# A change to a kernel

A Trainium2 kernel in raw Bass. Each change is traced through the code before it is run; then its result is given, and at the end why.

## The inputs

From the reference program:

~~~python
D_MODEL = 2048
BATCH = 1
SEQ = 256
DEPTH = 1
N_HEADS = 16
HEAD_DIM = 64
N_KV = 4
HEADS_PER_KV = N_HEADS // N_KV
ATTN_WIDTH = N_HEADS * HEAD_DIM
KV_WIDTH = N_KV * HEAD_DIM
N_NSA_BRANCHES = 3
CMP_BLOCK = 32
CMP_STRIDE = 16
CMP_HIDDEN = 4 * HEAD_DIM
SEL_BLOCK = 64
N_SEL = 16
N_FORCED_LOCAL = 2
WINDOW = 512
Q_CHUNK = 32
FORCE_BONUS = 1e4
NEG_INF = -1e30
ROPE_THETA = 500000.0
ROPE_DIM = HEAD_DIM // 4
HEAD_OUT_WIDTH = D_MODEL // N_HEADS
MAX_POS_OFFSET = 1024
POOL_WINDOWS = (2, 4, 8, 16)
POOL_GROUPS = 4
POOL_WIDTH = 1024
POOL_GROUP_WIDTH = POOL_WIDTH // POOL_GROUPS
POOL_OUT_WIDTH = D_MODEL // POOL_GROUPS
N_MERGE_BRANCHES = 2
IN_SPLITS = (ATTN_WIDTH, KV_WIDTH, KV_WIDTH, KV_WIDTH, KV_WIDTH, KV_WIDTH, KV_WIDTH,
             N_HEADS * N_NSA_BRANCHES, POOL_WIDTH, N_MERGE_BRANCHES * D_MODEL)
IN_WIDTH = ATTN_WIDTH + 6 * KV_WIDTH + N_HEADS * N_NSA_BRANCHES + POOL_WIDTH + N_MERGE_BRANCHES * D_MODEL
N_EXPERT_GROUPS = 4
TOP_K_EXPERTS = 2
def setup_inputs(seed=0):
    out = dict(first_inputs(seed))
    for name, value in second_inputs(seed + 1).items():
        if name != "x":
            out[name + "_2"] = value
    return out
def setup_inputs(seed=0):
    import zlib
    import numpy as np
    out = dict(_drawn_inputs(seed))
    spreads = {}
    factors = {'q_norm_g': 4.662,
     'k_norm_cmp_g': 5.221,
     'k_norm_slc_g': 3.815,
     'k_norm_swa_g': 5.253,
     'cmp_pos_emb_k': 8.0,
     'cmp_pos_emb_v': 4.656,
     'b_router_group': 3.125,
     'a_b_r_2': 8.0,
     'a_b_i_2': 8.0,
     'b_norm_g_2': 4.221,
     'b_subln_g_2': 3.05,
     'b_router_expert': 8.0}
    for name, (base, spread) in spreads.items():
        noise = np.random.default_rng([zlib.crc32(name.encode()), seed]).standard_normal(out[name].shape)
        drawn = base * np.exp(spread * noise) if base else spread * noise
        out[name] = __import__('jax').numpy.asarray(drawn.astype(out[name].dtype))
    for name, factor in factors.items():
        out[name] = (out[name] * factor).astype(out[name].dtype)
    return out
~~~

## The kernel

This version passes the check below. Parts that the changes do not touch are left out, as marked.

~~~python
from contextlib import ExitStack
import numpy as np
import concourse.bass as bass
from concourse import mybir
F32 = mybir.dt.float32
F32R = mybir.dt.float32r
BF16 = mybir.dt.bfloat16
I32 = mybir.dt.int32
ALU = mybir.AluOpType
ACT = mybir.ActivationFunctionType
AX = mybir.AxisListType
ds = bass.ds
P = 128
# ... lines 14 to 18 left out
ALL, QT = slice(0, TB), slice(0, S)
TOK = slice(META, TB)
HEADS, HD, NKV = 16, 64, 4
HPK = HEADS // NKV
KVW = NKV * HD
NB = 3
CMP_BLOCK, CMP_STRIDE = 32, 16
NCMP = (S - CMP_BLOCK) // CMP_STRIDE + 1
CMP_HID = 4 * HD
ATTN_W = HEADS * HD
# ... lines 29 to 43 left out
THETA, ROPE = 500000.0, HD // 4
# ... lines 45 to 74 left out
def const_parts():
    k, m = np.arange(P)[:, None], np.arange(P)[None, :]
    same = (k // HD) == (m // HD)
    rot = np.where(same & (m % HD < ROPE // 2) & (k == m + ROPE // 2), -1.0, 0.0) \
        + np.where(same & (m % HD >= ROPE // 2) & (m % HD < ROPE) & (k == m - ROPE // 2), 1.0, 0.0)
    d = np.arange(P) % HD
    freq = np.float32(THETA) ** (-(2 * (d % (ROPE // 2))).astype(np.float32) / np.float32(ROPE))
    t = np.arange(P)[:, None] + P * np.arange(2)[None, :]
    return [
        ("ident", np.eye(P)), ("hones", same), ("rot", rot),
        ("dup0", k == m % HD), ("dup1", k == HD + m % HD),
# ... lines 86 to 89 left out
def mask_parts():
# ... lines 91 to 93 left out
    return [("ident16", np.eye(P)), ("causal", np.where(k <= q, 0.0, NEG)),
# ... lines 95 to 103 left out
for _n, _w in [("g_attn", KT), ("g_ffn", KT), ("g_a", KT), ("g_mlp0", KT), ("g_kv", KT), ("g_b", KT),
               ("g_mlp1", KT), ("g_final", KT), ("pool_scale", KT), ("conv_w", CONV * RT), ("conv_b", RT),
               ("b_r", RT), ("b_i", RT), ("lam", RT), ("g_q", 1), ("g_kc", 1), ("g_ks", 1), ("g_kw", 1),
               ("g_sub", 2), ("pos_k", 16), ("pos_v", 16), ("w2k", 2 * P), ("w2v", 2 * HD),
# ... lines 108 to 122 left out
def mixer_moe_rnn_attention(nc, A, out):
    with ExitStack() as ctx:
        def at(name, shape, word, dt=F32):
            n = int(np.prod(shape[1:])) // (2 if dt == BF16 else 1)
            end = -(-(word + n) // 8) * 8
            assert end <= (nc.sbuf_usable_end - FIRST_BYTE) // 4, (name, end)
            return nc.alloc_sbuf_tensor_at(name, shape, dt, offset=FIRST_BYTE + 4 * word), end
# ... lines 130 to 139 left out
        sqsum, w = at("sqsum", [P, TB], w)
        zb, w = at("zb", [P, 2, 2, TB], w)
        small, WORK = at("small", [P, 24], w)
        eps, invt, g_q8, sub_eps = small[:, 0:1], small[:, 2:4], small[:, 4:5], small[:, 1:2]
        def par(name, a=0, b=None):
            o, n = PARAM[name]
            return aux[:, o + a:o + (n if b is None else b)]
        def col(name, kt):
            return aux[:, ds(PARAM[name][0] + kt, 1)]
        ident, hones, rot = par("ident"), par("hones"), par("rot")
        dup = [par("dup0"), par("dup1")]
        ident16, causal16, cmp16 = maskb[:, 0:P], maskb[:, P:2 * P], maskb[:, 2 * P:288]
        gh1, w = at("gh1", [P, KT, S], WORK, F32R)
        gl1, w_pb = at("gl1", [P, KT, S], w, F32R)
        pb, w_ym = at("pb", [P, KT, S], w_pb)
        ym, w = at("ym", [P, KT, S], w_ym)
        qT, w_og = at("qT", [P, 8, S], w)
        og, w_wh = at("og", [HD, HPK, S], w_og)
        wh, w_kd = at("wh", [HD, HEADS, P], w_wh)
        kdup, w = at("kdup", [P, 2, NKV, S], w_kd)
        vtok, w_pr = at("vtok", [P, 2, 2, KVW], w)
        probs, w = at("probs", [P, HPK, 528], w_pr)
        pts, w = at("pts", [P, 2, 512], w)
        krope, w = at("krope", [P, 2, S], w)
        kcT, w = at("kcT", [P, NKV, NCMP], w)
        vcT, w = at("vcT", [NCMP, NKV, HD], w)
        gates, w = at("gates", [P, 2, HEADS, NB], w)
        stat, w = at("stat", [P, 64], w)
        xp, w = at("xp", [P, 2, 2, S], w_pr)
        xsq, w = at("xsq", [P, 2, S], w)
        xrt, w = at("xrt", [P, 2, S], w)
        xn, w = at("xn", [P, 2, S], w)
        xs, w = at("xs", [P, 2, S], w)
        ropec, w = at("ropec", [P, S], w_og)
        ropes, w = at("ropes", [P, S], w)
        chid, w = at("chid", [P, 2, 2, NKV * NCMP], w)
        ck, w = at("ck", [P, 4, NKV * NCMP], w)
        assert w <= w_wh
        wgate, _ = at("wgate", [P, KT, HEADS * NB], w_kd)
        angle, _ = at("angle", [P, 6, S], w_ym)
        posi, _ = at("posi", [P, S], w_ym + 6 * S, I32)
        mask32, _ = at("mask32", [P, 288], w_ym + 7 * S)
        xsqr, _ = at("xsqr", [P, KT, S], w_pb)
        cw1 = [at("cw1k", [P, KT, CMP_HID], w_pb)[0], at("cw1v", [P, KT, CMP_HID], w_ym)[0]]
        flat, _ = at("flat", [P, 2, KT, NKV, NCMP], w_wh)
        pw, _ = at("pw", [P, 3, 2, S], w_wh)
        ph, w = at("ph", [P, 8, S], w_ym, F32R)
        pl, w = at("pl", [P, 8, S], w, F32R)
        yh, w = at("yh", [P, KT, S], WORK, F32R)
# ... lines 189 to 246 left out
        psx = ctx.enter_context(nc.psum_tensor("psx", [P, 4, 512], F32))
# ... lines 248 to 266 left out
        chid_mm, chid_act, kc_mm, kc_sq, kc_ss, kc_rt, kc_n, kc_rot, kc_done = (
            sem(n) for n in ("chid_mm", "chid_act", "kc_mm", "kc_sq", "kc_ss", "kc_rt", "kc_n", "kc_rot", "kc_done"))
# ... lines 269 to 271 left out
        s_mm, s_max, s_exp, coef, p_scaled, pt_mm, pt_out, o_mm, o_out, ho_mm, ho_out = (
            sem(n) for n in ("s_mm", "s_max", "s_exp", "coef", "p_scaled", "pt_mm", "pt_out", "o_mm", "o_out",
# ... lines 274 to 292 left out
        def blocks_of(i):
            return [(b, 256 * b + P * k, k, P) for k in range(i + 1) for b in range(2)] + [(2, 512, 0, NCMP)]
        block = ctx.enter_context(nc.Block())
        @block.sync
        def _(sp):
# ... lines 298 to 352 left out
            for u in range(60):
# ... lines 354 to 356 left out
                if g is not None:
# ... lines 358 to 361 left out
                    for a, m, r0, r1 in BPIECES:
                        c = BOFF[a] + RBLK * m - BC[a]
                        sp.dma_start(band[r0 - P * a:r1 - P * a, :, c:c + RBLK],
                                     A["a_w_ri"][:, 4 * g + m, r0 - RBLK * m:r1 - RBLK * m, :].rearrange("j r c -> r j c"))\
# ... lines 366 to 383 left out
            for j, (pair, h) in enumerate(((0, 0), (1, 0), (0, 1), (1, 1))):
# ... lines 385 to 396 left out
        def _(pe):
            def unit(u, slot, half, nhalf, pair, rh, rl, mid=None, free=None, need=None):
                pe.wait_ge(lo_ready, u + 1)
                if half == 0 and free is not None:
# ... lines 401 to 403 left out
                c = [slice(0, P), slice(P, 2 * P)]
                for k in range(8):
                    kt = 8 * half + k
# ... lines 407 to 471 left out
            def spread(src, n):
# ... lines 473 to 476 left out
                for g in range(NKV):
# ... lines 478 to 498 left out
            def compress_out():
# ... lines 500 to 505 left out
                for g in range(NKV):
                    for kt in range(2):
                        m = pe.matmul(psx[0:NCMP, 2, HD * g:HD * g + HD],
                                      chid[:, 1, kt, NCMP * g:NCMP * g + NCMP],
                                      par("w2v", HD * kt, HD * kt + HD), start=kt == 0, stop=kt == 1)
                m.then_inc(kc_mm, 1)
            def compress_squares():
                pe.wait_ge(kc_sq, 1)
                pe.matmul(psx[:, 0, 0:60], hones, ck[:, 1, :], start=True, stop=True).then_inc(kc_ss, 1)
            def compress_rotate():
                pe.wait_ge(kc_n, 1)
                pe.matmul(psx[:, 1, 0:60], rot, ck[:, 2, :], start=True, stop=True).then_inc(kc_rot, 1)
# ... lines 518 to 540 left out
            for j in range(2):
# ... lines 542 to 545 left out
                for g in range(2):
                    pe.wait_ge(pooled_lo, 2 * j + g + 1)
                    for n in range(4):
# ... lines 549 to 552 left out
                        for kt in range(2):
                            t, c = 2 * POOL_ORDER[2 * j + g] + kt, slice(P * n, P * n + P)
                            pe.matmul(o, hw[:, 1 - g, kt, c], ph[:, t, :], start=kt == 0, stop=False)
                            pe.matmul(o, hw[:, 1 - g, kt, c], pl[:, t, :], start=False, stop=False)
                            m = pe.matmul(o, lw[:, 1 - g, kt, c], ph[:, t, :], start=False, stop=kt == 1)
                        if n % 2 == 1:
                            if g == 1 and n == 3:
                                m.then_inc(unit_done, 1)
                            else:
                                m.then_inc(wp_half, 1)
            def scores(g, i, r0):
                K = P * (i + 1)
                n = 2 * (2 * g + i) + r0 // 2
                if n == 0:
                    pe.wait_ge(mask_ready, 1)
                    pe.wait_ge(head_done, 6)
                    pe.wait_ge(kc_done, 2)
                    pe.wait_ge(aux_taken, 6)
                    pe.wait_ge(stat_rt, 1)
                if r0 == 2:
                    pe.wait_ge(s_exp, n)
                elif i == 0 and g > 0:
                    pe.wait_ge(pt_out, 8 * g)
                elif i == 1 and g > 0:
# ... lines 577 to 584 stand in the diff
                    q = qT[half, h // 2, P * i:P * i + P]
                    for b in range(2):
# ... lines 587 to 593 stand in the diff
            def turn(g, i, j):
                n = 8 * g + (3 if i else 0) + j
                b, c, _, K = blocks_of(i)[j]
                pe.wait_ge(p_scaled, 4 * (2 * g + i) + 4)
                if j >= 2:
                    pe.wait_ge(pt_out, n - 1)
                for r in range(HPK):
                    m = pe.transpose(psx[0:K, j % 2, P * r:P * r + P], probs[:, r, c:c + K], ident)
                m.then_inc(pt_mm, 1)
            def values(g, i, j):
                n = 8 * g + (3 if i else 0) + j
# ... lines 605 to 610 stand in the diff
                pe.wait_ge(o_out, 2 * g + 2)
                pe.wait_ge(wh_in, 16)
                pe.wait_ge(pt_out, 8 * g + (11 if g < 3 else 8))
                for r in range(HPK):
                    m = pe.matmul(psx[:, r // 2, 256 * (r % 2):256 * (r % 2) + 256], wh[:, HPK * g + r, :],
# ... lines 616 to 636 stand in the diff
                for j in range(8):
                    u = U0["merge"] + 8 * g + j
                    i, s = j // 4, 2 * (j % 4)
# ... lines 640 to 645 stand in the diff
            pairs_stage("wout", 8, 2, lambda kt: yh[:, kt, :], lambda kt: yl[:, kt, :], first=need_y,
                        mid=lambda: heads_out(NKV - 1))
            def stats(r, T, by_token=False):
                pe.wait_ge(sq_used, 8 * r + 2)
                m = pe.matmul(psx[:, 0, 0:T], ones[:, :], sqsum[:, 0:T], start=True, stop=True)
                if by_token:
                    for i in range(2):
                        m = pe.matmul(psx[:, 1, i:i + 1], sqsum[:, P * i:P * i + P], ones[:, 0:1], start=True, stop=True)
                m.then_inc(stat_mm, 1)
            def router():
                stats(1, S, True)
                pe.wait_ge(rg_ready, 1)
                for i in range(2):
                    for kt in range(KT):
                        m = pe.matmul(psx[:, 2, 32 * i:32 * i + 20], hT[:, kt, META + P * i:META + P * i + P],
                                      rg[:, kt, :], start=kt == 0, stop=kt == KT - 1)
                m.then_inc(rl_mm, 1)
            def turn_weights():
                pe.wait_ge(comb_done, 1)
                for i in range(2):
                    m = pe.transpose(psx[0:NEXP, 3, P * i:P * i + P], comb[:, i, :], ident)
                m.then_inc(comb_t, 1)
            def weights_out(n):
# ... lines 669 to 672 left out
                for e in range(8 * n, 8 * n + 8):
                    m = pe.matmul(psx[:, (e % 8) // 2, 256 * (e % 2):256 * (e % 2) + 256],
                                  par("ident")[0:NEXP, e:e + 1].to_broadcast([NEXP, P]), combT[:, :], start=True, stop=True)
# ... lines 676 to 697 left out
            def out_tiles(u, slot, h, l, lo_kt, nkt, banks, first, last):
                pe.wait_ge(lo_ready, u + 1)
                hw, lw = (x[:, slot, :].rearrange("p (kt n) -> p kt n", kt=nkt) for x in (high, low))
                for n in range(4):
                    for k in range(nkt):
                        kt, c = lo_kt + k, slice(P * n, P * n + P)
# ... lines 704 to 750 left out
            def turn_v(t):
# ... lines 752 to 754 left out
                for j in range(2):
                    for k, (t0, n) in enumerate(TILES2):
# ... lines 757 to 760 left out
            def scores2(a):
# ... lines 762 to 768 left out
                for i in range(2):
                    K = META + P + P * i
                    for c in range(2):
                        o = psx[:, 0, K * c:K * c + K] if i == 0 else psx[:, 1 + c, 0:K]
                        pe.matmul(o, q2[:, a % 2, c, P * i:P * i + P], kT2[:, 2 * a + c, 0:K], start=True, stop=False)
                        m = pe.matmul(o[:, K - P:K], ident16, causal16, start=False, stop=True)
# ... lines 775 to 784 left out
            def values2(a):
                pe.wait_ge(a_pt, a + 1)
                for f in range(2):
                    o = psx[:, 1, S * f:S * f + S]
                    c = slice(2 * P * a + P * f, 2 * P * a + P * f + P)
# ... lines 790 to 800 left out
            for u in range(48):
# ... lines 802 to 805 left out
                def mid():
# ... lines 807 to 810 left out
                    elif u >= 34:
# ... lines 812 to 823 left out
            for j, (pair, h) in enumerate(((0, 0), (1, 0), (0, 1), (1, 1))):
# ... lines 825 to 828 left out
                def mid():
# ... lines 830 to 832 left out
                    elif j == 1:
# ... lines 834 to 839 left out
        def _(act):
# ... lines 841 to 844 left out
            def hi_c(u):
                hi(u, u % SLOTS, u // SLOTS)
            act.dma_start(aux[:, :], A["aux"]).then_inc(aux_in, 16)
            act.wait_ge(aux_in, 16)
            for t in range(8):
# ... lines 850 to 854 left out
                if t == 3:
                    hi_c(0)
# ... lines 857 to 859 left out
            act.dma_start(posi[:, :], A["positions"].to_broadcast([P, S]))\
                .then_inc(pos_in, 16)
            hi_c(1)
# ... lines 863 to 873 left out
            def head_root(m):
# ... lines 875 to 877 left out
                act.activation(xrt[:, :, :].rearrange("p a t -> p (a t)"), psx[:, 0, :], ACT.Sqrt,
                               scale=1.0 / HD, bias=eps).then_inc(head_rt, 1)
# ... lines 880 to 895 left out
            def kc_take():
                act.wait_ge(kc_mm, 1)
                act.activation(ck[:, 0, :], psx[:, 1, 0:60], ACT.Copy)
                act.activation(ck[:, 1, :], psx[:, 1, 0:60], ACT.Square).then_inc(kc_sq, 1)
                act.activation(vcT[:, :, :].rearrange("n g d -> n (g d)"), psx[0:NCMP, 2, 0:NKV * HD], ACT.Copy)\
                    .then_inc(kc_done, 1)
            def kc_root():
                act.wait_ge(kc_ss, 1)
                act.activation(ck[:, 3, :], psx[:, 0, 0:60], ACT.Sqrt, scale=1.0 / HD, bias=eps).then_inc(kc_rt, 1)
# ... lines 905 to 918 left out
            after.setdefault(17, []).append(lambda: take_keys(0, 3))
            after.setdefault(20, []).extend([chid_silu, lambda: take_values(1, 4)])
            after.setdefault(21, []).append(lambda: take_keys(1, 5))
            after.setdefault(23, []).append(kc_take)
            after.setdefault(24, []).append(kc_root)
            for n, u in enumerate((24, 26, 27, 28)):
                after.setdefault(u, []).append(lambda n=n: pool_hi(n))
            for u in range(30):
                hi_c(u + 2)
                for f in after.get(u, []):
                    f()
            def exps(g, i, r0):
                n = 2 * (2 * g + i) + r0 // 2
                K = P * (i + 1)
                act.wait_ge(s_max, n + 1)
                if n >= 2:
                    act.wait_ge(pt_mm, 8 * g + (3 if i else 0))
                    act.wait_ge(coef, n - n % 2)
                for r in (r0, r0 + 1):
                    for b in range(2):
# ... lines 939 to 945 stand in the diff
            def take_turned(g, i, j):
                n = 8 * g + (3 if i else 0) + j
                K = blocks_of(i)[j][3]
                act.wait_ge(pt_mm, n + 1)
                if n >= 2:
                    act.wait_ge(o_mm, n - 1)
                act.activation(pts[0:K, n % 2, :], psx[0:K, j % 2, :], ACT.Copy).then_inc(pt_out, 1)
            def take_o(g, i):
                act.wait_ge(o_mm, 8 * g + (8 if i else 3))
                if g:
                    act.wait_ge(ho_mm, g)
                act.activation(og[:, :, P * i:P * i + P], psx[0:HD, 3, :].rearrange("p (r t) -> p r t", r=HPK), ACT.Copy)\
                    .then_inc(o_out, 1)
            def merge_tanh(b):
                act.wait_ge(acc_free, B0["merge"] + b + 1)
                o = zb[:, b % 2, :, 0:S] if b % 4 >= 2 else ym[:, 4 * (b // 4) + 2 * (b % 4):4 * (b // 4) + 2 * (b % 4) + 2, :]
                act.activation(o, zb[:, b % 2, :, 0:S], ACT.Tanh, scale=0.5).then_inc(merge_t, 1)
            act.wait_ge(unit_done, U0["merge"])
            for g in range(NKV):
                for j in range(8):
# ... lines 966 to 991 stand in the diff
                act.activation(yh[:, 2 * t:2 * t + 2, :], ym[:, 2 * t:2 * t + 2, :], ACT.Copy, scale=0.5)\
                    .then_inc(y_hi, 1)
            def hi_loop(u, i, per):
                act.wait_ge(raw_in[u % SLOTS], i * (4 * per) + 16 * (u // SLOTS) + 16)
                act.activation(high[:, u % SLOTS, :], raw[:, u % SLOTS, :], ACT.Copy).then_inc(hi_ready, 1)
            def resid_stage(name, r, per, split, gain, gh, tok, last=False, u_off=0, b_off=0):
                T = tok.stop - tok.start
                def body(i):
                    for pr in range(2):
                        for j in range(per):
                            k = U0[name] + u_off + pr * per + j + 2
                            if not (isinstance(i, int) and i * 2 * per + k >= NUNITS):
                                hi_loop(k, i, 2 * per)
                        act.wait_ge(acc_free, i * 2 + (B0[name] + b_off + pr + 1))
                        resid(i * 2 + pr, i * 2 + pr, pr, r, split, gain, gh, tok)
                with act.Fori(0, 3 if last else 4) as i:
                    body(i)
                if last:
                    body(3)
            def resid(t, n, pr, r, split, gain, gh, tok):
# ... lines 1012 to 1026 left out
            hi_c(U0["experts"] + 2)
            root(1, S, True)
            hi_c(U0["experts"] + 3)
# ... lines 1030 to 1049 left out
            hi_c(U0["a_in"] + 2)
# ... lines 1051 to 1053 left out
            def gates_rt(k):
                q = slice(2 * (k % 2), 2 * (k % 2) + 2)
# ... lines 1056 to 1077 left out
            for u in range(60):
                k = (u - 9) // 2
                if u:
                    hi_c(U0["a_in"] + u + 2)
# ... lines 1082 to 1096 left out
            def mlp(name, r, T, base, nxt, last=False):
                for c in range(4):
# ... lines 1099 to 1109 left out
                    if c == 0:
                        hi_c(U0[name] + 2)
# ... lines 1112 to 1120 left out
            def take_v(t):
                act.wait_ge(v_mm, t + 1)
                c = slice(256 * t, 256 * t + 256)
# ... lines 1124 to 1157 left out
            for u in range(48):
# ... lines 1159 to 1167 left out
                hi_c(U0["v"] + u + 2)
# ... lines 1169 to 1187 left out
            for j in range(4):
                if j == 0:
                    square2(DH - 2)
                hi_c(U0["o"] + j + 2)
# ... lines 1192 to 1195 left out
                elif j == 1:
# ... lines 1197 to 1203 left out
            def body(i):
                for pr in range(2):
                    for j in range(2):
                        hi_loop(U0["o"] + 4 + 2 * pr + j + 2, i, 4)
                    act.wait_ge(acc_free, i * 2 + (B0["o"] + 2 + pr + 1))
                    resid(i * 2 + (2 + pr), i * 2 + (2 + pr), pr, 5, 6, "g_mlp1", gh7, TOK)
            with act.Fori(0, 3) as i:
                body(i)
            mlp("mlp1", 5, S, NEXP + 32, (6, 2, 7, None, None, TOK), last=True)
            root(6, S)
        @block.vector
        def _(dve):
            chain = Chain(dve, chain_dve)
            link = chain.link
            def lo(u, slot):
                dve.wait_ge(hi_ready, u + 1)
                dve.tensor_tensor(low[:, slot, :], raw[:, slot, :], high[:, slot, :].bitcast(F32), ALU.subtract)\
                    .then_inc(lo_ready, 1)
            def lo_c(u):
                lo(u, u % SLOTS)
            def over2(ap):
                return ap.unsqueeze(1).to_broadcast([ap.shape[0], 2, ap.shape[-1]])
            dve.memset(small[:, 0:1], EPS)
            dve.memset(small[:, 1:2], SUB_EPS)
            dve.memset(ones[:, :], 1.0).then_inc(setup, 1)
            dve.wait_ge(aux_in, 16)
            def g_low(t, gain, gh, gl, tok, n):
                dve.wait_ge(g_hi, n)
                for k in range(2):
                    f = lambda x: x.rearrange("p a t -> p (a t)")
                    m = dve.scalar_tensor_tensor(f(gl[:, ds(t * 2 + k, 1), :]), f(hT[:, ds(t * 2 + k, 1), tok]),
                                                 col(gain, t * 2 + k), f(gh[:, ds(t * 2 + k, 1), :]).bitcast(F32),
                                                 ALU.mult, ALU.subtract)
                m.then_inc(g_lo, 1)
            for t in range(8):
                g_low(t, "g_attn", gh1, gl1, TOK, t + 1)
                if t == 3:
                    lo_c(0)
            lo_c(1)
            dve.wait_ge(x_squared, 1)
            dve.tensor_reduce(sqsum[:, 0:S], xsqr[:, :, :].rearrange("p k t -> p t k"), AX.X, ALU.add).then_inc(x_summed, 1)
            dve.wait_ge(mask_in, 16)
            dve.tensor_copy(maskb[:, :], mask32[:, :]).then_inc(mask_ready, 1)
            dve.wait_ge(wg_in, 16)
            dve.tensor_tensor(wgate[:, :, :], wgate[:, :, :],
                              par("g_attn").unsqueeze(2).to_broadcast([P, KT, HEADS * NB]), ALU.mult).then_inc(wg_scaled, 1)
            def first_inv():
                dve.wait_ge(stat_rt, 1)
                link(dve.reciprocal(inv[:, 0:S], inv[:, 0:S]))
                link(dve.reciprocal(invt, invt))
                link(dve.tensor_scalar(g_q8, par("g_q"), HD ** -0.5, None, ALU.mult))
# ... lines 1255 to 1271 left out
            def gate_take():
# ... lines 1273 to 1279 left out
                link(dve.tensor_tensor(gates[:, :, :, 0], gates[:, :, :, 0],
                                       par("seen").unsqueeze(2).to_broadcast([P, 2, HEADS]), ALU.mult))
# ... lines 1282 to 1296 left out
                dve.tensor_tensor(xs[:, :, :], psx[:, 1, :].rearrange("p (a t) -> p a t", a=2), over2(ropes[:, :]), ALU.mult)\
                    .then_inc(head_s, 1)
            def flatten(j, n):
                dve.wait_ge(raw_aux, n + 1)
                pos = par("pos_k" if j == 0 else "pos_v")
                for g in range(NKV):
                    v = psx[:, 2 + g // 2, 256 * (g % 2):256 * (g % 2) + 256].rearrange("p (m c e) -> p e c m", c=8, e=2)
                    for e in range(2):
                        hp = slice(HD * e, HD * e + HD)
                        for k in range(2):
                            m = dve.tensor_tensor(flat[hp, j, 8 * k:8 * k + 8, g, :], v[hp, e, :, k:k + NCMP],
                                                  pos[hp, 8 * k:8 * k + 8].unsqueeze(2).to_broadcast([HD, 8, NCMP]), ALU.add)
                    if g == 3:
                        m.then_inc(aux_taken, 1)
            def kc_norm():
                dve.wait_ge(kc_rt, 1)
                link(dve.reciprocal(ck[:, 3, :], ck[:, 3, :]))
                dve.scalar_tensor_tensor(ck[:, 2, :], ck[:, 0, :], par("g_kc"), ck[:, 3, :], ALU.mult, ALU.mult).then_inc(kc_n, 1)
            def kc_rope():
                dve.wait_ge(kc_rot, 1)
                f = lambda x: x.rearrange("p (g n) -> p g n", g=NKV)
                at_end = lambda x: x.rearrange("p (n c) -> p c n", c=16)[:, 15, 1:16].unsqueeze(1).to_broadcast([P, NKV, NCMP])
                link(dve.tensor_tensor(f(ck[:, 3, :]), f(psx[:, 1, 0:60]), at_end(ropes[:, :]), ALU.mult))
                link(dve.tensor_tensor(f(ck[:, 0, :]), f(ck[:, 2, :]), at_end(ropec[:, :]), ALU.mult))
                dve.tensor_tensor(kcT[:, :, :], f(ck[:, 0, :]), f(ck[:, 3, :]), ALU.add).then_inc(kc_done, 1)
            def pool_low(n):
                g = POOL_ORDER[n]
                dve.wait_ge(pooled_hi, n + 1)
                dve.tensor_tensor(pl[:, 2 * g:2 * g + 2, :], pw[:, 0, :, :], ph[:, 2 * g:2 * g + 2, :].bitcast(F32),
                                  ALU.subtract).then_inc(pooled_lo, 1)
            after = {0: [first_inv], 2: [gate_take], 3: [angles]}
            normed = {0: 0, 1: 1, 2: 2, 3: 3, 6: 4, 8: 5}
            for p, m in normed.items():
                after.setdefault(2 * p + 2, []).append(lambda p=p, m=m: head_norm(p, m))
                after.setdefault(2 * p + 4, []).append(lambda m=m: head_sine(m))
            after.setdefault(10, []).append(lambda: flatten(0, 0))
            after.setdefault(12, []).append(lambda: flatten(1, 1))
            after.setdefault(24, []).append(kc_norm)
            after.setdefault(25, []).append(kc_rope)
            spread_at = {4: 1, 5: 2, 7: 3, 9: 5}
            for n in range(2):
                after.setdefault(24 + 2 * n, []).append(lambda n=n: pool_low(n))
            for u in range(28):
                lo_c(u + 2)
                for f in after.get(u, []):
                    f()
                if u % 2:
                    p = u // 2
                    dve.wait_ge(unit_done, u + 1)
                    if p - 2 in spread_at:
                        dve.wait_ge(raw_aux, spread_at[p - 2])
                    elif p >= 12:
                        dve.wait_ge(pooled, p - 11)
                    take_pair(p, xp[:, p % 2, :, :]).then_inc(acc_free, 1)
            pool_low(2)
            for j in range(2):
                lo_c(U0["wpool"] + j + 2)
                for q in range(4):
                    b = B0["wpool"] + 4 * j + q
                    if j == 0 and q == 2:
                        pool_low(3)
                    if q == 3:
                        dve.wait_ge(unit_done, U0["wpool"] + j + 1)
                    else:
                        dve.wait_ge(wp_half, 3 * j + q + 1)
                    for k in range(2):
                        t = 4 * POOL_ORDER[2 * j + q // 2] + 2 * (q % 2) + k
                        m = dve.tensor_scalar(pb[:, t, :], acc[:, 2 * (b % 2) + k, 0:S], col("pool_scale", t), None, ALU.mult)
                    m.then_inc(acc_free, 1)
            def maxima(g, i, r0):
                n = 2 * (2 * g + i) + r0 // 2
                K = P * (i + 1)
# ... lines 1369 to 1375 stand in the diff
                dve.wait_ge(s_exp, n + 1)
                if n:
                    dve.wait_ge(p_scaled, 2 * n)
                link(dve.reciprocal(stat[:, 24 + a:24 + b], stat[:, 12 + a:12 + b]))
                dve.tensor_tensor(stat[:, 36 + a:36 + b], stat[:, 24 + a:24 + b],
                                  gates[:, i, HPK * g + r0:HPK * g + r0 + 2, :].rearrange("p h b -> p (h b)"), ALU.mult)\
                    .then_inc(coef, 1)
                dve.wait_ge(coef, n + 1)
                K = P * (i + 1)
                for r in (r0, r0 + 1):
                    pr = probs[:, r, 0:512].rearrange("p (b k) -> p b k", b=2)[:, :, 0:K]
                    c = stat[:, 36 + NB * r + 1:36 + NB * r + 3].unsqueeze(2).to_broadcast([P, 2, K])
                    dve.tensor_tensor(pr, pr, c, ALU.mult)
                    dve.tensor_scalar(probs[:, r, 512:512 + NCMP], probs[:, r, 512:512 + NCMP],
                                      stat[:, 36 + NB * r:37 + NB * r], None, ALU.mult).then_inc(p_scaled, 1)
            def take_merge(b):
                u = U0["merge"] + 2 * b + 2
                dve.wait_ge(unit_done, u)
                if b >= 2:
                    dve.wait_ge(merge_t, b - 1)
                take_pair(B0["merge"] + b, zb[:, b % 2, :, 0:S]).then_inc(acc_free, 1)
            def gate_pool(b):
                t = 4 * (b // 4) + 2 * (b % 4 - 2)
                dve.wait_ge(merge_t, b + 1)
                link(dve.scalar_tensor_tensor(pb[:, t:t + 2, :], zb[:, b % 2, :, 0:S], 1.0, pb[:, t:t + 2, :], ALU.add, ALU.mult))
            def merge_group(g):
                dve.wait_ge(ho_mm, g + 1)
                y = ym[:, 4 * g:4 * g + 4, :]
                dve.scalar_tensor_tensor(y, y, 1.0, psx[:, 0:2, :].rearrange("p a (b t) -> p (a b) t", b=2), ALU.add, ALU.mult)\
                    .then_inc(ho_out, 1)
                dve.wait_ge(ho_out, g + 1)
                dve.tensor_tensor(y, y, pb[:, 4 * g:4 * g + 4, :], ALU.add).then_inc(y_done, 1)
            for g in range(NKV):
                for j in range(8):
                    u = U0["merge"] + 8 * g + j
                    i, s = j // 4, j % 4
                    if s == 0:
# ... lines 1413 to 1422 stand in the diff
                        take_merge(4 * g + j // 2)
                        if j >= 5:
                            gate_pool(4 * g + j // 2)
            for t in range(8):
                if t == 6:
                    merge_group(NKV - 1)
                dve.wait_ge(y_hi, t + 1)
                dve.scalar_tensor_tensor(yl[:, 2 * t:2 * t + 2, :], ym[:, 2 * t:2 * t + 2, :], 0.5,
                                         yh[:, 2 * t:2 * t + 2, :].bitcast(F32), ALU.mult, ALU.subtract).then_inc(y_lo, 1)
            def lo_loop(k, i, per):
                dve.wait_ge(hi_ready, i * per + (k + 1))
                dve.tensor_tensor(low[:, k % SLOTS, :], raw[:, k % SLOTS, :], high[:, k % SLOTS, :].bitcast(F32), ALU.subtract)\
                    .then_inc(lo_ready, 1)
            def resid_stage(name, per, split, gain, gh, gl, tok, add, last=False, u_off=0, b_off=0):
                T = add.stop - add.start
                def body(i):
                    for pr in range(2):
                        for j in range(per):
                            k = U0[name] + u_off + pr * per + j
                            if not (isinstance(i, int) and i * 2 * per + k + 2 >= NUNITS):
                                lo_loop(k + 2, i, 2 * per)
# ... lines 1444 to 1462 left out
            over4 = lambda x: x.unsqueeze(2).to_broadcast([P, 2, 4])
            tt, ts_ = (lambda o, a, b, op: link(dve.tensor_tensor(o, a, b, op))), dve.tensor_scalar
            order = par("order").rearrange("p (i e) -> p i e", i=2)
            peak = lambda o, x: link(dve.tensor_reduce(o, x, AX.X, ALU.max))
# ... lines 1467 to 1480 left out
            link(dve.tensor_reduce(r1[:, 2, :], e4, AX.X, ALU.add))
            link(dve.reciprocal(r1[:, 2, :], r1[:, 2, :]))
            for i in range(2):
                link(dve.tensor_tensor(r44[:, i, :, :], rl[:, i, 4:20].rearrange("p (g e) -> p g e", g=NGRP),
                                       group[:, i, :].unsqueeze(2).to_broadcast([P, NGRP, EPG]), ALU.mult))
                link(dve.tensor_reduce(r4[:, 3, i, :], r44[:, i, :, :].rearrange("p g e -> p e g"), AX.X, ALU.add))
# ... lines 1487 to 1498 left out
            for i in range(2):
                m = dve.tensor_tensor(comb[:, i, :].rearrange("p (g e) -> p g e", g=NGRP),
                                      group[:, i, :].unsqueeze(2).to_broadcast([P, NGRP, EPG]),
                                      r4[:, 4, i, :].unsqueeze(1).to_broadcast([P, NGRP, EPG]), ALU.mult)
            m.then_inc(comb_done, 1)
            even = weight[:, :, :].rearrange("p (e two) t -> p e two t", two=2)[:, :, 0, :]
            def take_weights(n):
                dve.wait_ge(wt_mm, n + 1)
                dve.tensor_tensor(even[:, 8 * n:8 * n + 8, :], psx[:, :, :].rearrange("p a (b t) -> p (a b) t", b=2),
                                  inv[:, 0:S].unsqueeze(1).to_broadcast([P, 8, S]), ALU.mult).then_inc(wt_out, 1)
            def expert(i):
# ... lines 1510 to 1524 left out
                wt = weight[:, ds(i * 2, 1), :].to_broadcast([P, 2, S])
# ... lines 1526 to 1599 left out
            for u in range(60):
# ... lines 1601 to 1611 left out
                elif u < 40 and u % 2:
# ... lines 1613 to 1652 left out
            def root_k():
# ... lines 1654 to 1660 left out
                for j in range(2):
                    link(dve.tensor_tensor(lv[:, 2 * j, :], lv[:, 2 * j, :], lv[:, 2 * j + 1, :], ALU.mult))
                    m = dve.tensor_reduce(st2[:, 12 + j:13 + j], lv[:, 2 * j, :], AX.X, ALU.add)
# ... lines 1664 to 1671 left out
            def rope2(t, b, to, cos, sin, tok, done):
                if t:
                    dve.wait_ge(done, t)
                elif done is q_done:
# ... lines 1676 to 1678 left out
                for a, z in ((slice(0, 64), slice(64, P)), (slice(64, P), slice(0, 64))):
# ... lines 1680 to 1685 left out
            def maxima2(a):
                dve.wait_ge(a_sc, a + 1)
                dve.tensor_reduce(st2[:, 0:2], psx[:, 0, 0:2 * (META + P)].rearrange("p (c k) -> p c k", c=2), AX.X, ALU.max,
                                  negate=True)
                dve.tensor_reduce(st2[:, 2:4], psx[:, 1:3, 0:TB], AX.X, ALU.max, negate=True).then_inc(a_max, 1)
            def attn2(a):
# ... lines 1692 to 1694 left out
                tt(c.rearrange("p (i c) -> p i c", i=2), c.rearrange("p (i c) -> p i c", i=2),
                   st2[:, 18:20].unsqueeze(1).to_broadcast([P, 2, 2]), ALU.mult)
                for i, pr in enumerate((pr0, pr1)):
# ... lines 1698 to 1703 left out
            def take_o(a):
                dve.wait_ge(a_pv, a + 1)
                dve.tensor_copy(oT[:, 2 * a:2 * a + 2, :].rearrange("p a t -> p (a t)"), psx[:, 1, :]).then_inc(a_o, 1)
# ... lines 1707 to 1721 left out
            for u in range(48):
# ... lines 1723 to 1729 left out
                if u >= 34 and u % 2 == 0 and a:
                    take_o(a - 1)
# ... lines 1732 to 1738 left out
                if u % 2 and u != 31:
# ... lines 1740 to 1745 left out
                    elif u < 32:
# ... lines 1747 to 1751 left out
            for a in range(DH - 2):
                low_o(a)
                if a == 1:
                    take_o(DH - 2)
            for j in range(4):
# ... lines 1757 to 1762 left out
                elif j == 1:
                    take_o(DH - 1)
# ... lines 1765 to 1794 left out
        def _(pool):
            chain = Chain(pool, chain_pool)
            link = chain.link
            def over2(ap):
                return ap.unsqueeze(1).to_broadcast([ap.shape[0], 2, ap.shape[-1]])
# ... lines 1800 to 1810 left out
            for m in range(4):
                rope(m, qT[:, 2 * m:2 * m + 2, :])
                if m == 0:
                    pool.wait_ge(x_summed, 1)
                    pool.wait_ge(table_ready, 1)
                    for j, n in enumerate(("cmp_w1_k", "cmp_w1_v")):
# ... lines 1817 to 1856 left out
            pool.wait_ge(y_done, NKV)
            pool.tensor_tensor(rg[:, :, :], par("router").rearrange("p (kt n) -> p kt n", n=20),
                               par("g_ffn").unsqueeze(2).to_broadcast([P, KT, 20]), ALU.mult).then_inc(rg_ready, 1)
# ... lines 1860 to 1863 left out
            for k in range(RT // 2):
                q = slice(2 * (k % 2), 2 * (k % 2) + 2)
# ... lines 1866 to 1872 left out
            pool.dma_start(lv[:, :, :].rearrange("p a d -> p (a d)"), A["lam_vecs"].to_broadcast([P, 4 * HD2]))\
# ... lines 1874 to 1877 left out
def _packed(inputs):
# ... lines 1879 to 1889 left out
    cols += [i[n][0].reshape(16, 2, HD).transpose(1, 2, 0).reshape(P, 16) for n in ("cmp_pos_emb_k", "cmp_pos_emb_v")]
    w2k = i["cmp_w2_k"][0].reshape(2, P, HD).transpose(1, 0, 2)
    cols += [np.concatenate([w2k, w2k], axis=2).reshape(P, 2 * P),
             i["cmp_w2_v"][0].reshape(2, P, HD).transpose(1, 0, 2).reshape(P, 2 * HD)]
# ... lines 1894 to 1925 left out
~~~

## The check

Each version is built for the chip and then run in the instruction-level simulator with its race detector on. The run must end, and the outputs must be finite and agree with the reference within bounds. A version can fail by a data race, a semaphore race, a deadlock, NaN or inf, wrong values, a read of memory that it has not written, or a refusal by the build. The simulator fills memory that was never written with NaN and refuses most reads of bytes that still belong to an earlier tile.

## Change 1, to the kernel above

~~~diff
--- before.py
+++ after.py
@@ -577,8 +577,6 @@
                     pe.wait_ge(ho_out, g)
                 elif i == 1:
                     pe.wait_ge(pt_out, 3)
-                if n and r0 == 0:
-                    pe.wait_ge(o_out, 2 * g + i)
                 for r in (r0, r0 + 1):
                     h = HPK * g + r
                     half = slice(HD * (r % 2), HD * (r % 2) + HD)
@@ -587,7 +585,7 @@
                         pe.matmul(psx[:, r % 2, 256 * b:256 * b + K], q, kdup[half, b, g, 0:K], start=True, stop=False)
                         pe.matmul(psx[:, r % 2, 256 * b + P * i:256 * b + P * i + P], ident16, causal16,
                                   start=False, stop=True)
-                    c = psx[:, 2 + r % 2, 16 * (r // 2):16 * (r // 2) + NCMP]
+                    c = psx[:, 2, 16 * r:16 * r + NCMP]
                     pe.matmul(c, q, kcT[half, g, :], start=True, stop=False)
                     m = pe.matmul(c, ident16, cmp16[:, 16 * i:16 * i + NCMP], start=False, stop=True)
                 m.then_inc(s_mm, 1)
@@ -605,6 +603,8 @@
                 b, _, k, K = blocks_of(i)[j]
                 v = vcT[:, g, :] if b == 2 else vtok[:, b, k, HD * g:HD * g + HD]
                 pe.wait_ge(pt_out, n + 1)
+                if j == 0 and n:
+                    pe.wait_ge(o_out, 2 * g + i)
                 m = pe.matmul(psx[0:HD, 3, :], v, pts[0:K, n % 2, :], start=j == 0, stop=j == NT[i] - 1)
                 m.then_inc(o_mm, 1)
             def heads_out(g):
@@ -616,21 +616,22 @@
                                   og[:, r, :], start=True, stop=True)
                 m.then_inc(ho_mm, 1)
             def slot_work(g, i, s):
-                if s in (0, 2):
-                    scores(g, i, s)
-                elif s == 4:
+                if s == 0:
+                    if g and not i:
+                        values(g - 1, 1, 4)
+                    scores(g, i, 0)
+                elif s == 2:
+                    scores(g, i, 2)
+                elif s == 5:
                     turn(g, i, 0), turn(g, i, 1)
-                elif s == 5:
+                elif s == 6:
                     values(g, i, 0), values(g, i, 1), turn(g, i, 2)
                     if i:
                         turn(g, i, 3)
-                elif s == 6:
+                elif s == 7:
                     values(g, i, 2)
                     if i:
                         values(g, i, 3), turn(g, i, 4)
-                elif s == 7:
-                    if i:
-                        values(g, i, 4)
                     elif g:
                         heads_out(g - 1)
             for g in range(NKV):
@@ -640,6 +641,7 @@
                     slot_work(g, i, s)
                     b = B0["merge"] + 4 * g + j // 2
                     unit(u, u % SLOTS, j % 2, 2, b, *x1, free=b - 1, mid=lambda: slot_work(g, i, s + 1))
+            values(NKV - 1, 1, 4)
             def need_y(kt):
                 if kt % 2 == 0:
                     pe.wait_ge(y_lo, kt // 2 + 1)
@@ -939,7 +941,7 @@
                         act.activation(probs[:, r, 256 * b:256 * b + K], psx[:, r % 2, 256 * b:256 * b + K], ACT.Exp,
                                        bias=stat[:, 2 * r + b:2 * r + b + 1],
                                        accum_out=stat[:, 12 + NB * r + 1 + b:12 + NB * r + 2 + b])
-                    m = act.activation(probs[:, r, 512:512 + NCMP], psx[:, 2 + r % 2, 16 * (r // 2):16 * (r // 2) + NCMP],
+                    m = act.activation(probs[:, r, 512:512 + NCMP], psx[:, 2, 16 * r:16 * r + NCMP],
                                        ACT.Exp, bias=stat[:, 8 + r:9 + r],
                                        accum_out=stat[:, 12 + NB * r:13 + NB * r])
                 m.then_inc(s_exp, 1)
@@ -966,26 +968,27 @@
                     u = U0["merge"] + 8 * g + j
                     i, s = j // 4, j % 4
                     if s == 0:
+                        if g and not i:
+                            take_o(g - 1, 1)
                         exps(g, i, 0)
                     elif s == 1:
                         exps(g, i, 2)
-                    elif s == 2:
-                        take_turned(g, i, 0), take_turned(g, i, 1)
-                    elif i:
-                        take_turned(g, i, 4)
-                    hi_c(u + 2)
-                    if s == 2:
+                    elif s == 3:
                         take_turned(g, i, 2)
                         if i:
                             take_turned(g, i, 3)
-                    elif s == 3 and not i:
-                        take_o(g, 0)
-                    if j == 7 and g < NKV - 1:
-                        take_o(g, 1)
+                    hi_c(u + 2)
+                    if s == 2:
+                        take_turned(g, i, 0), take_turned(g, i, 1)
+                    elif s == 3:
+                        if i:
+                            take_turned(g, i, 4)
+                        else:
+                            take_o(g, 0)
                     if j % 2:
                         merge_tanh(4 * g + j // 2)
             for t in range(8):
-                if t == 3:
+                if t == 0:
                     take_o(NKV - 1, 1)
                 act.wait_ge(y_done, t // 2 + 1)
                 act.wait_ge(unit_done, U0["wout"])
@@ -1369,7 +1372,9 @@
                 dve.wait_ge(s_mm, n + 1)
                 dve.tensor_reduce(stat[:, 2 * r0:2 * r0 + 4],
                                   psx[:, 0:2, :].rearrange("p a (b k) -> p (a b) k", b=2)[:, :, 0:K], AX.X, ALU.max, negate=True)
-                dve.tensor_reduce(stat[:, 8 + r0:10 + r0], psx[:, 2:4, 8 * r0:8 * r0 + NCMP], AX.X, ALU.max, negate=True)\
+                dve.tensor_reduce(stat[:, 8 + r0:10 + r0],
+                                  psx[:, 2, 16 * r0:16 * r0 + 32].rearrange("p (r n) -> p r n", r=2)[:, :, 0:NCMP],
+                                  AX.X, ALU.max, negate=True)\
                     .then_inc(s_max, 1)
             def weigh(g, i, r0):
                 n, a, b = 2 * (2 * g + i) + r0 // 2, NB * r0, NB * r0 + 2 * NB
@@ -1413,10 +1418,9 @@
                         maxima(g, i, 0)
                     elif s == 1:
                         maxima(g, i, 2)
-                        weigh(g, i, 2)
                     lo_c(u + 2)
-                    if s == 0:
-                        weigh(g, i, 0)
+                    if s < 2:
+                        weigh(g, i, 2 * s)
                     if j == 3 and g:
                         merge_group(g - 1)
                     if j % 2:
~~~

### Trace

1. Hunks, in order.
- PE `scores`: drops `if n and r0 == 0: pe.wait_ge(o_out, 2 * g + i)`.
- PE `scores`: compressed scores move from bank `2 + r % 2` to bank 2, columns `16 * r`.
- PE `values`: gains `pe.wait_ge(o_out, 2 * g + i)` for j == 0 and n > 0; bank 3.
- `slot_work`: turns 0 and 1 go to slot 5; values 0, 1 and turns 2, 3 to slot 6; values 2, 3, turn 4 or `heads_out(g - 1)` to slot 7. `values(g-1, 1, 4)` goes to slot 0 of the next g, or after the loop for g = 3.
- ACT `exps`: reads bank 2 at `16 * r`.
- ACT loop: `take_o(g-1, 1)` moves to the next g's start; `take_turned` and `hi_c` are reordered; the last `take_o` moves to t == 0.
- DVE `maxima`: reads `psx[:, 2, 16*r0:16*r0+32]`.
- DVE loop: `weigh(g, i, 2)` runs after `lo_c(u + 2)`.

2. Columns in bank 2. r = 0..3 give 0:15, 16:31, 32:47, 48:63. `maxima` with r0 = 0 views 0:32 as [P, 2, 16] and keeps 15 of each, giving r = 0 and 1; r0 = 2 views 32:64. The output `stat[:, 8 + r0:10 + r0]` has two columns, and `exps` biases with `8 + r`. Columns 15, 31, 47 and 63 are dropped by `[:, :, 0:NCMP]`, so nothing unwritten is read. VectorE takes one PSUM input, which is legal.

3. Do `start=True` groups in one bank spoil each other? The PSUM page says that the flag clears bits over the whole bank and leaves data. Group r = 0 is finished by its `cmp16` matmul before r = 1 starts, so neither group is open across the other's start. The values stay.

4. Do r = 0 and r = 1 now write one bank from different row tiles? `half` is partitions 0:64 for even r and 64:128 for odd r, and both now reach bank 2. The PSUM page warns of a collision between row tiles running at once. The PE order is c(r=0) on rows 0:64, then the `ident16`, `cmp16` matmul on all 128 rows into bank 2, then r = 1: a half-row matmul to bank 1, a full-row `causal16` matmul, both again, then c(r=1). Full-row matmuls, which use both row groups, stand between the two half-row writes, and the Trainium skill says that matmuls start and complete in program order. Adjacent half-row and full-row writes to one bank were already there. The exposure is real in kind, but these intervening instructions separate the two tiles.

5. Can PE write bank 2 while ACT or DVE reads it? For r0 = 2, `pe.wait_ge(s_exp, n)` with n = 1 means that `exps` of r0 = 0 has finished, and `exps` itself waited for `s_max`. For the next (g, i), PE has already passed `turn`'s `p_scaled >= 4*(2g+i)+4`, and `weigh` waits `s_exp` before it. Every read of bank 2 precedes the next `scores`.

6. Did the dropped `o_out` wait also guard bank 3? `scores` no longer touches bank 3; `values` does. First trip: n = 0 has no `o_out` wait, but PE has passed `aux_taken >= 6` and `kc_done >= 2`. At (0,1): n = 3 waits `o_out >= 1`, from `take_o(0,0)`. At (1,0): n = 8 waits `o_out >= 2`, from `take_o(0,1)`. At (3,1): n = 27 waits `o_out >= 7`, from `take_o(3,0)`. Each wait stands before the `start=True` matmul that overwrites what `take_o` reads.

7. Is the bank 3 accumulation broken by delaying `values(g-1,1,4)`? Between `values(…,3)` and `values(…,4)` PE runs turn 4 (bank 0) and unit halves (accumulators `acc`). `heads_out` is in i = 0 only and uses banks 0 and 1. No other bank 3 write is printed in that gap.

8. Banks 0 and 1. Turns 0 and 1 follow `p_scaled`, so scores are consumed. Turn 2 waits `pt_out >= n-1`, so turned tile 0 has been taken; turns 3 and 4 likewise. `heads_out(g-1)` waits `pt_out >= 8g+3`, all three tiles of (g,0). `scores(g,1,0)` waits `ho_out >= g`, after `merge_group` has read them; g = 0 uses `pt_out >= 3`. `scores(g,0,0)` waits `pt_out >= 8g`. These counts still match the moved calls.

9. pts slots: `take_turned` waits `o_mm >= n-1`, so values n-2 is done. For n = 8: `o_mm >= 7`, values 6, issued in slot 7 of (0,1). For n = 9: `o_mm >= 8`, values 7, issued in slot 0 of g = 1. For n = 7: values 5, before turn 4. Both halves of the double buffer are covered.

10. Deadlock, trip (1,0), j = 0. PE: `values(0,1,4)` waits `pt_out >= 8`, from `take_turned(0,1,4)` at the end of ACT's previous iteration. ACT: `take_o(0,1)` waits `o_mm >= 8`, just issued, and `ho_mm >= 1`. Who gives `ho_mm >= 1`? `take_o(g-1,1)` has its own g = 0, so `if g` skips it; at (2,0) `take_o(1,1)` waits `ho_mm >= 1`, from `heads_out(0)` in (1,0) slot 7. That closes it.

11. Trip j = 2 and j = 3. ACT now does `hi_c(u + 2)` before taking turns 0 and 1. The slot-freeing waits of sync are left out; suppose the tightest case, that unit u must finish first. Its mid work is turns 0 and 1, which need only `p_scaled`, given by DVE in j = 1. At j = 3 unit u's mid needs tiles 2 and 3, which ACT takes before `hi_c`; turn 4 needs only tile 2; `heads_out` needs `8g+3` and `o_out >= 2g`, both already supplied. `take_o(g,0)` comes after. Nothing PE needs is behind that `hi_c`.

12. DVE: `weigh(g,i,2)` after `lo_c(u+2)`. ACT at j = 1 runs `exps(…,2)` then `hi_c(u+2)`; PE's slot 3 has no work, so unit u finishes without `p_scaled`. `take_merge` and `merge_tanh` follow in the same order. `exps` of the next pair waits `coef >= n`, already counted, and `pt_mm` 8g or 8g+3, from turns issued earlier. probs are not overwritten early.

13. Tail. PE runs `values(3,1,4)` with `pt_out >= 32`, before wout. ACT at t == 0 runs `take_o(3,1)`: `o_mm >= 32`, `ho_mm >= 3` from `heads_out(2)` in (3,0). Then `y_done >= 1` from `merge_group(0)`. `heads_out(3)` waits `o_out >= 8`, supplied; DVE's `merge_group(3)` at t == 6 waits `ho_mm >= 4`, and ACT waits `y_done >= 4` only from t = 6. The mid's exact place inside `pairs_stage` is left out, but the first half needs y tiles 0 to 3 only, if it runs as `unit` does.

14. og: `take_o(g-1,1)` writes tokens 128:256 before `heads_out(g-1)` through `o_out >= 2g`; `take_o(g,0)` waits `ho_mm >= g`. No overwrite of values still to be read.

15. Weighing. No count disagrees and no cycle appears. The riskiest new access is bank 2 shared by both row halves and by all four heads; the full-row `cmp16` and `causal16` matmuls and `pe.wait_ge(s_exp, n)` close it. The second is bank 3 reuse, closed by the moved `o_out` wait in `values`. The forecast is a pass, with the row-tile rule and the left-out sync waits as the remaining doubt.

Verdict before the run: it passes the check (chance of passing: 84 in 100).

### Result

The version failed with a data race.

~~~text
PsumBankConflict: PSUM bank conflict (core 0): PE WRITE(psx) and the earlier PE WRITE(psx) both use PSUM bank 6, partitions 0-31, and nothing orders them: the earlier instruction is PE instruction #1592 and engine PE is only synchronized with PE instructions through #1563. PSUM collision: two Tensor Engine matmuls from different row tiles (stationary operands at SBUF partitions 0 and 64, tiling mode 64x128) write the same PSUM bank quadrant (partitions 0-127 and 0-127) without ordering. The PE array runs different row tiles of one tiling mode concurrently; on trn2 this is NRT error 1004 (PSUM_COLLISION) at 4 or more fp32 columns per matmul and silently wrong sums at 1-2 columns.
Prior Instruction I-3168 :  PE Matmult out=[dt.float32@psx_set+1024:[[2048, 128], [1, 15]]] in=[dt.float32@kcT_72_set:[[60, 64], [1, 15]], dt.float32@qT_64_set:[[2048, 64], [1, 128]]] start_tensor_calc=True stop_tensor_calc=False tile_size=(64, 128) tile_position=(0, 0) 
Current Instruction I-3174 :  PE Matmult out=[dt.float32@psx_set+1040:[[2048, 128], [1, 15]]] in=[dt.float32@kcT_72_set+3840:[[60, 64], [1, 15]], dt.float32@qT_64_set+131072:[[2048, 64], [1, 128]]] start_tensor_calc=True stop_tensor_calc=False tile_size=(64, 128) tile_position=(64, 0) 
~~~

## Trying a fix

Both instructions are from `scores`. The prior one, PE #1592 (I-3168), is the compressed product of r = 0: offset 1024 is column 0 of psx bank 2, and the stationary operand starts at partition 0. The current one, I-3174, is that of r = 1: offset 1040 is column 16 of the same bank, with qT offset 131072 = 64 * 2048, partition 64. The changed line `c = psx[:, 2, 16 * r:16 * r + NCMP]` gave both row tiles one bank; formerly `2 + r % 2` parted them. PE had synchronized only through #1563, and the full-row matmuls between, on which step 4 relied, do not count as ordering. Banks 0 and 1 are full at K = 256, and bank 3 must stay free, so a completion wait before each odd head is needed.

~~~diff
--- before.py
+++ after.py
@@ -265,4 +265,5 @@
             sem(n) for n in ("head_sq", "head_mm", "head_rt", "head_n", "head_rot", "head_s", "head_done"))
         raw_aux, aux_taken = sem("raw_aux"), sem("aux_taken")
+        cmp_row = sem("cmp_row")
         chid_mm, chid_act, kc_mm, kc_sq, kc_ss, kc_rt, kc_n, kc_rot, kc_done = (
             sem(n) for n in ("chid_mm", "chid_act", "kc_mm", "kc_sq", "kc_ss", "kc_rt", "kc_n", "kc_rot", "kc_done"))
@@ -587,6 +588,10 @@
                                   start=False, stop=True)
                     c = psx[:, 2, 16 * r:16 * r + NCMP]
+                    if r % 2:
+                        pe.wait_ge(cmp_row, n + 1)
                     pe.matmul(c, q, kcT[half, g, :], start=True, stop=False)
                     m = pe.matmul(c, ident16, cmp16[:, 16 * i:16 * i + NCMP], start=False, stop=True)
+                    if r % 2 == 0:
+                        m.then_inc(cmp_row, 1)
                 m.then_inc(s_mm, 1)
             def turn(g, i, j):
~~~

Each `scores` call increments `cmp_row` once, on the even head's last matmul, and the odd head waits for n + 1, so the two row tiles are ordered. The wait counts only earlier PE work and cannot deadlock. From r = 1 to r = 2, `s_exp` orders the tiles; from r = 3 to the next r = 0, `p_scaled` does. The new risk is the extra semaphore, whose helper is left out, or a later fault in the moved calls. A pass is likely. Chance of passing: 86 in 100.

The patched version passed the check.

With `cmp_row` added, the check passes, so the rest of the change shows no fault in it. The wait cures the conflict, though the patched version was not run on a chip. It holds the odd head's compressed product until the even head's `cmp16` matmul ends. "is needed" is too strong: writing bank 2 from one row tile only would also do.

## Why change 1 failed

The rule that decides the case is in the message and on the PSUM page: matmuls from different row tiles of one tiling mode must not write one bank quadrant unless software orders them.

In the kernel before the change, the parity `r % 2` that picked the row half also picked the bank. Each bank therefore got compressed scores from one half only, and that protected these lines.

The message and the PSUM page name error 1004 for such pairs at 4 or more fp32 columns per matmul, and these are above that. The full-row matmuls between this pair may change its timing, so harm on a chip is unclear.

The trace in hindsight. Step 4 went wrong. It found both row tiles in bank 2 and then closed with "these intervening instructions separate the two tiles". It rested on program order of matmuls, but the page that gives this order also leaves the synchronisation between row tiles to software. The code between c(r=0) and c(r=1) holds five matmuls, the `cmp16` one and two pairs for `b`, and no `wait_ge`; that absence was visible before the run.

The step granted that the exposure "is real in kind" and noted that half-row and full-row writes to one bank were already adjacent. That precedent says nothing about two different 64-row tiles.

Step 15 repeated the error: it let the full-row matmuls and `pe.wait_ge(s_exp, n)` close the bank 2 access, though that wait stands before r0 = 2 and not between r = 0 and r = 1. It kept the row-tile rule only as doubt. The patched version adds one wait there and passes with the moved calls as they were, which agrees with the forecast of the other steps without proving each of their counts.

To carry over. When a change packs matmul outputs into one PSUM bank, list the start partition of each stationary operand. Different row tiles of one tiling mode, here at 0 and 64, need a semaphore wait or an explicit drain between them where they write one bank quadrant, or else separate banks; in this check, full-row matmuls issued between them did not count as order.
